# A change to a kernel

A Trainium2 kernel in Tile. Each change is traced through the code before it is run; then its result is given, and at the end why.

## The inputs

From the reference program:

~~~python
D_MODEL = 2048
BATCH = 1
SEQ = 512
DEPTH = 1
MIX_WIDTH = D_MODEL
ATTN_WIDTH = MIX_WIDTH // 2
SSM_WIDTH = MIX_WIDTH - ATTN_WIDTH
ATTN_HEAD_DIM = 128
ATTN_HEADS = ATTN_WIDTH // ATTN_HEAD_DIM
MOBA_BLOCK = 256
MOBA_TOPK = 3
Q_CHUNK = 32
SSM_HEAD_DIM = 64
SSM_HEADS = SSM_WIDTH // SSM_HEAD_DIM
SSM_GROUPS = 2
SSM_HEADS_PER_GROUP = SSM_HEADS // SSM_GROUPS
SSM_STATE = 128
SSM_CONV = 4
SSD_CHUNK = 128
XBC_WIDTH = SSM_WIDTH + 2 * SSM_GROUPS * SSM_STATE
IN_COLS = 3 * ATTN_WIDTH + SSM_WIDTH + XBC_WIDTH + SSM_HEADS
SPLIT_POINTS = (ATTN_WIDTH, 2 * ATTN_WIDTH, 3 * ATTN_WIDTH,
                3 * ATTN_WIDTH + SSM_WIDTH, 3 * ATTN_WIDTH + SSM_WIDTH + XBC_WIDTH)
D_FF = 5632
FFN_CONV = 3
EPS = 1e-6
kernel_name = "hymba_moba_ssd_convglu"
_drawn_inputs = setup_inputs
def setup_inputs(seed: int = 0) -> dict:
    key = jax.random.key(seed)
    ks = jax.random.split(key, 17)
    def nrm(k, shape, scale):
        return jax.random.normal(k, shape, jnp.float32) * scale
    x = nrm(ks[0], (BATCH, SEQ, D_MODEL), 1.0)
    norm1_w = 1.0 + nrm(ks[1], (DEPTH, D_MODEL), 0.02)
    w_in = nrm(ks[2], (DEPTH, D_MODEL, IN_COLS), D_MODEL ** -0.5)
    q_norm_w = 1.0 + nrm(ks[3], (DEPTH, ATTN_HEAD_DIM), 0.02)
    k_norm_w = 1.0 + nrm(ks[4], (DEPTH, ATTN_HEAD_DIM), 0.02)
    ssm_conv_w = nrm(ks[5], (DEPTH, SSM_CONV, XBC_WIDTH), SSM_CONV ** -0.5)
    ssm_conv_b = nrm(ks[6], (DEPTH, XBC_WIDTH), 0.02)
    dt0 = jnp.exp(jax.random.uniform(ks[7], (DEPTH, SSM_HEADS), jnp.float32,
                                     minval=math.log(1e-3), maxval=math.log(1e-1)))
    dt_bias = dt0 + jnp.log(-jnp.expm1(-dt0))
    a_log = jnp.log(jax.random.uniform(ks[8], (DEPTH, SSM_HEADS), jnp.float32, minval=1.0, maxval=16.0))
    d_skip = 1.0 + nrm(ks[9], (DEPTH, SSM_HEADS), 0.1)
    ssm_norm_w = 1.0 + nrm(ks[10], (DEPTH, SSM_WIDTH), 0.02)
    w_out = nrm(ks[11], (DEPTH, MIX_WIDTH, D_MODEL), MIX_WIDTH ** -0.5)
    norm2_w = 1.0 + nrm(ks[12], (DEPTH, D_MODEL), 0.02)
    w_up = nrm(ks[13], (DEPTH, D_MODEL, 2 * D_FF), D_MODEL ** -0.5)
    ffn_conv_w = nrm(ks[14], (DEPTH, FFN_CONV, 2 * D_FF), FFN_CONV ** -0.5)
    ffn_conv_b = nrm(ks[15], (DEPTH, 2 * D_FF), 0.02)
    w_down = nrm(ks[16], (DEPTH, D_FF, D_MODEL), D_FF ** -0.5)
    return {"x": x, "norm1_w": norm1_w, "w_in": w_in, "q_norm_w": q_norm_w, "k_norm_w": k_norm_w,
            "ssm_conv_w": ssm_conv_w, "ssm_conv_b": ssm_conv_b, "dt_bias": dt_bias, "a_log": a_log,
            "d_skip": d_skip, "ssm_norm_w": ssm_norm_w, "w_out": w_out, "norm2_w": norm2_w,
            "w_up": w_up, "ffn_conv_w": ffn_conv_w, "ffn_conv_b": ffn_conv_b, "w_down": w_down}
def setup_inputs(seed=0):
    import zlib
    import numpy as np
    out = dict(_drawn_inputs(seed))
    spreads = {}
    factors = {'norm1_w': 2.95,
     'q_norm_w': 8.0,
     'k_norm_w': 8.0,
     'ssm_conv_b': 3.015,
     'ssm_norm_w': 4.67,
     'norm2_w': 4.558,
     'ffn_conv_b': 4.542,
     'd_skip': 24.324}
    for name, (base, spread) in spreads.items():
        noise = np.random.default_rng([zlib.crc32(name.encode()), seed]).standard_normal(out[name].shape)
        drawn = base * np.exp(spread * noise) if base else spread * noise
        out[name] = __import__('jax').numpy.asarray(drawn.astype(out[name].dtype))
    for name, factor in factors.items():
        out[name] = (out[name] * factor).astype(out[name].dtype)
    return out
~~~

## The kernel

This version passes the check below. Parts that the changes do not touch are left out, as marked.

~~~python
import math
from contextlib import ExitStack
import concourse.bass as bass
import concourse.tile as tile
from concourse import mybir
from concourse._compat import with_exitstack
import concourse._compat as _compat
def _warn_once_fixed(msg, *args, **kwargs):
    kwargs.pop("level", None)
    pass
_compat.warn_once_per_call_stack = _warn_once_fixed
_compat.log.warn_once_per_call_stack = _warn_once_fixed
try:
    import concourse.bass as _b
    _b.log.warn_once_per_call_stack = _warn_once_fixed
except Exception:
    pass
F32 = mybir.dt.float32
F32R = mybir.dt.float32r
BF = mybir.dt.bfloat16
AF = mybir.ActivationFunctionType
OP = mybir.AluOpType
AX = mybir.AxisListType
D = 2048
S = 512
NK = D // 128
DH = 128
NH = 8
FF = 5632
NF = FF // 128
EPS = 1e-6
W_OFF, X_OFF, F_OFF = 20, 36, 4
HALF = 288
NEG = -1e30
# ... lines 35 to 39 left out
NPC = _n
_PC["fcw"], _PC["fcb"], NPF = 0, 264, 352
OT = [x for j in range(8) for x in (j, j + 8)]
PASSES = [(0, 7), (7, 8), (15, 7)]
KT1, KT3, K11, KT2, K21, K22, KT4 = range(7)
PLACE = [4, 5, 0, 6, 2, 3, 7]
KIND = {"P5": KT1, "P7": KT3, "P1": K11, "P6": KT2, "P2": K21, "P3": K22, "P4": KT4}
def plan():
    L = []
    def fm(c0):
        L.extend(("fm", c0, h) for h in range(2))
    XB = 4096
# ... lines 52 to 54 left out
    def pair(p):
        h = 2 * p
        fm(h * DH), fm(1024 + h * DH), fm(h * DH + DH)
        L.extend(("v", p, k) for k in range(0, NK, 4))
        fm(1024 + h * DH + DH)
# ... lines 60 to 66 left out
OK_ORDER = list(range(8, 16)) + list(range(8))
def layout(x, norm1_w, w_in, q_norm_w, k_norm_w, ssm_conv_w, ssm_conv_b, dt_bias, a_log,
# ... lines 69 to 72 left out
    W = w_in[0].reshape(NK, 128, -1)
    def pack(blk):
        return blk.transpose(1, 0, 2).reshape(128, -1)
# ... lines 76 to 92 left out
    first = [np.concatenate([Wo[OK_ORDER[k:k + 2], :, t] for t in OT[:4]], axis=2) for k in range(0, NK, 2)]
# ... lines 94 to 96 left out
    wu = c(Wu.transpose(4, 3, 0, 2, 1, 5).reshape(-1, 128, 1024))
# ... lines 98 to 100 left out
    pf = np.zeros((128, NPF), x.dtype)
    def put(name, arr, pp=pp):
        pp[:, _PC[name]:_PC[name] + arr.shape[1]] = arr
    put("nw1", norm1_w[0].reshape(16, 128).T)
# ... lines 105 to 116 left out
    def __init__(self, eng, key, clk):
        self.eng, self.key, self.clk = eng, key, clk
# ... lines 119 to 135 left out
    def __getattr__(self, name):
        fn = getattr(self.eng, name)
        def call(out, *args, **kw):
            c = self.clk
            t = c[self.key]
            if c["last"][0] != self.key and self.key != "pe":
                t = max(t, c["last"][1])
            c[self.key] = t + self.cost(name, out, args)
            c["last"] = (self.key, c[self.key])
            return fn(out, *args, **kw)
        return call
@with_exitstack
def body(ctx, tc, xT, wi, wz, wo, wu, wd0, wd1, wd2, pp, pf, outT, dbg={}):
    nc = tc.nc
    clk = {"pe": 0.0, "act": 0.0, "dve": 0.0, "pool": 0.0, "last": ("pe", 0.0)}
    V, A_, T, G = (Paced(e, k, clk) for e, k in
                   ((nc.vector, "dve"), (nc.scalar, "act"), (nc.tensor, "pe"), (nc.gpsimd, "pool")))
    consts = ctx.enter_context(tc.tile_pool(name="consts", bufs=1))
    pstack = ExitStack()
    psum = pstack.enter_context(tc.tile_pool(name="psum", bufs=4, space=bass.MemoryType.PSUM))
    dram = ctx.enter_context(tc.tile_pool(name="scratch", bufs=1, space=bass.MemoryType.DRAM))
    ab, cw, work = ExitStack(), ExitStack(), ExitStack()
    wpool = ab.enter_context(tc.tile_pool(name="w", bufs=3))
    abp = ab.enter_context(tc.tile_pool(name="ab", bufs=1))
    cpool = cw.enter_context(tc.tile_pool(name="c", bufs=1, side="right"))
    wk = work.enter_context(tc.tile_pool(name="work", bufs=1, side="right"))
    ctx.enter_context(tc.manual_schedule())
    def acc_tile():
        return psum.tile([128, 512], F32, name="acc", bufs=5)
    def sm_tile():
        return psum.tile([128, 512], F32, name="sm", bufs=3)
    RW = 1024
    BEHIND = 2.5
    pieces = []
    raw_q = []
    state = {"dma": 0, "split": 0}
    def add_chunk(src, width, cuts, uses):
        ci = len(raw_q)
        raw_q.append((src, width))
        o = 0
        for w, u in zip(cuts, uses):
            pieces.append((ci, o, w, u))
            o += w
    raws, his, ready = {}, {}, {}
    def issue_dma(upto):
        while state["dma"] <= min(upto, len(raw_q) - 1):
            ci = state["dma"]
            src, width = raw_q[ci]
            r = wpool.tile([128, RW], F32, name="raw")
            if ci == 0:
                nc.sync.dma_start(r[:, :512], src[:, :512])
                nc.sync.dma_start(r[:, 512:width], src[:, 512:])
            else:
                nc.sync.dma_start(r[:, :width], src)
            raws[ci] = r
            state["dma"] += 1
    def issue_split(upto):
        while state["split"] <= min(upto, len(pieces) - 1):
# ... lines 194 to 196 left out
            h, l = (wpool.tile([128, 640], F32R, name=n)[:, W_OFF:] for n in ("hi", "lo"))
# ... lines 198 to 208 left out
    def dump(n, ap):
        if n in dbg:
            nc.sync.dma_start(dbg[n], ap)
    A, B = ([abp.tile([128, S + 64], F32R, name="%s%d" % (n, k))[:, X_OFF:X_OFF + S] for k in range(NK)]
            for n in "AB")
    C = [cpool.tile([128, S], F32, name=f"C{k}") for k in range(NK)]
    par = consts.tile([128, NPC], F32, name="par")
    identf = consts.tile([128, 128], F32, name="identf")
    identb = consts.tile([128, 128], BF, name="identb")
    tri = consts.tile([128, 128], F32, name="tri")
    ones = consts.tile([128, 128], F32, name="ones")
    maskb = consts.tile([128, 256], BF, name="maskb")
    rbc = consts.tile([128, S], F32, name="rbc")
    rstd = consts.tile([128, 4], F32, name="rstd")
    epsms = consts.tile([128, 4], F32, name="epsms")
    nhalf = consts.tile([128, 8], F32, name="nhalf")
    ebase = consts.tile([128, 1], F32, name="ebase")
    ea_log = consts.tile([128, 16], F32, name="ea_log")
    def pc(name, i=0, n=1):
        o = _PC[name] + i
        return (p2["par"] if name[0] == "f" else par)[:, o:o + n]
    def make_consts():
# ... lines 231 to 242 left out
        V.memset(maskb[:, 128:], NEG)
    def stat_mm(ssq, p=None):
        p = sm_tile() if p is None else p
        for t in range(4):
            T.matmul(p[:, t:t + 1], ssq[:, t * 128:(t + 1) * 128], ones[:, 0:1], start=True, stop=True)
        V.tensor_scalar(rstd, p[:, 0:4], 1.0 / D, EPS, op0=OP.mult, op1=OP.add)
    def stat_bc(p=None):
        p = sm_tile() if p is None else p
        for t in range(4):
            T.transpose(p[:, t * 128:(t + 1) * 128], rstd[:, t:t + 1].to_broadcast([128, 128]), identf)
        A_.activation(rbc, p, AF.Copy)
    def g_norm1(ssq):
        yield
        stat_mm(ssq)
        V.tensor_scalar(epsms, rstd, EPS, None, op0=OP.mult)
        G.tensor_tensor(rstd, rstd, nhalf[:, 0:4], op=OP.pow)
        G.tensor_tensor(ea_log, ebase.to_broadcast([128, 16]), pc("alog", 0, 16), op=OP.pow)
        yield
        stat_bc()
        st["n1"] = True
    def tmp():
        return wk.tile([128, 516], F32, name="t", bufs=5)
    u_t = wk.tile([128, 516], F32, name="u")
    st = {}
    gens = []
    def spawn(g, urgent=False):
        step([g, 0.0, urgent, 0])
    def step(e):
# ... lines 271 to 286 left out
        elif say == "later":
            e[2] = False
    def advance(force=False):
        for e in list(gens):
            e[3] += 1
            ready_ = clk["pe"] >= e[1]
            if force or (e[2] and (ready_ or e[3] > 1)) or \
                    (ready_ and max(clk["act"], clk["dve"]) < clk["pe"] + BEHIND):
                step(e)
    locks = set()
    def lock(n):
        while n in locks:
            yield
        locks.add(n)
    def ssm_group(g):
        return dict(xs=wk.tile([128, 4, 512], F32, name="xs"),
                    Bf=wk.tile([128, S], F32, name="Bf"), Bt=wk.tile([128, 4, 128], F32, name="Bt"),
                    Cf=wk.tile([128, S], F32, name="Cf"), sz=wk.tile([128, 4, 512], F32, name="sz"))
# ... lines 305 to 326 left out
    dtr = wk.tile([128, 4, 16], F32, name="dtr")
    loga = wk.tile([128, 4, 16], F32, name="loga")
    def g_dt():
# ... lines 330 to 332 left out
        xde = wk.tile([128, 512], F32, name="xde")
        na, e, s, s2, q = (xde[:, i * 64:(i + 1) * 64] for i in range(5))
# ... lines 335 to 338 left out
        V.tensor_scalar(s, e, 2.0, None, op0=OP.add)
        V.reciprocal(s, s)
        V.tensor_tensor(s, e, s, op=OP.mult)
        V.tensor_tensor(s2, s, s, op=OP.mult)
# ... lines 343 to 345 left out
        V.scalar_tensor_tensor(q, q, 1.0, s, op0=OP.add, op1=OP.mult)
        V.tensor_scalar(d, d, 0.0, None, op0=OP.max)
        V.scalar_tensor_tensor(d, q, 2.0, d, op0=OP.mult, op1=OP.add)
# ... lines 349 to 351 left out
    def g_ssm(g, sg):
# ... lines 353 to 355 left out
        acs = wk.tile([128, 4, 8], F32, name="acs")
        ex = wk.tile([128, 3, 4, 8], F32, name="ex")
        la = wk.tile([128, 4, 8], F32, name="la")
# ... lines 359 to 367 left out
        V.tensor_tensor(fl(1), fl(2), fl(0), op=OP.subtract)
        A_.activation(ex, ex, AF.Exp)
        h = wk.tile([128, 512], F32, name="h")
        yield
        pr = sm_tile()
        T.transpose(pr[:32, :128], acs.rearrange("p a b -> p (a b)"), identf)
        row = wk.tile([32, 128], F32, name="row")
        V.tensor_copy(row, pr[:32, :128])
        drow = dram.tile([4, 8, 128], F32, name="drow%d" % g)
# ... lines 377 to 386 left out
        for c in range(4):
            cs = slice(c * 128, (c + 1) * 128)
            E = [wk.tile([128, 4, 128], F32, name="E", bufs=2) for _ in range(2)]
# ... lines 390 to 399 left out
            xdt = wk.tile([128, 512], F32, name="xdt")
            xde = wk.tile([128, 512], F32, name="xde")
# ... lines 402 to 412 left out
            y = wk.tile([128, 512], F32, name="y")
# ... lines 414 to 432 left out
            ss = wk.tile([128, 1], F32, name="ss", bufs=2)
# ... lines 434 to 446 left out
    def g_q(acc, hd):
        qh = wk.tile([128, S], F32R, name="qh", bufs=2)
        ql = wk.tile([128, S], F32R, name="ql", bufs=2)
        A_.activation(qh, acc, AF.Copy, scale=pc("qw"))
# ... lines 451 to 455 left out
        scq = wk.tile([128, 4], F32, name="scq", bufs=3)
# ... lines 457 to 463 left out
    def g_head(acc, hd):
        kt = wk.tile([128, S], F32, name="kt")
        A_.activation(kt, acc, AF.Copy, scale=pc("kw"))
# ... lines 467 to 469 left out
        rk = wk.tile([128, 4], F32, name="rk", bufs=2)
# ... lines 471 to 480 left out
        kh = wk.tile([128, S], F32R, name="kh")
        kl = wk.tile([128, S], F32R, name="kl")
        V.tensor_tensor(kt, kt, p, op=OP.mult)
        A_.activation(kh, kt, AF.Copy)
        V.tensor_tensor(kl, kt, kh.bitcast(F32), op=OP.subtract)
        qh, ql = hd["q"]
        for half in range(2):
# ... lines 488 to 490 left out
            Pt = [wk.tile([128, 512], F32, name="P", bufs=2) for _ in range(nb_)]
            def pv(i):
                return Pt[i][:, :w] if half else Pt[0][:, i * 256:(i + 1) * 256]
            ps = [sm_tile() for _ in range(nb_)]
            def sv(i):
                return ps[i][:, :w] if half else ps[0][:, i * 256:(i + 1) * 256]
            mx = wk.tile([128, 2], F32, name="mx", bufs=2)
            sm = wk.tile([128, 2], F32, name="sum", bufs=2)
            nb = wk.tile([128, 2], F32, name="nb", bufs=2)
# ... lines 500 to 522 left out
            ph = wk.tile([128, 4, 256], F32R, name="PTh")
            pl = wk.tile([128, 4, 256], F32R, name="PTl")
# ... lines 525 to 547 left out
        st["head%d" % hd["i"]] = True
    def mm3(out, ah, al, bh, bl, first, last):
        T.matmul(out, ah, bh, start=first, stop=False)
        T.matmul(out, ah, bl, start=False, stop=False)
        T.matmul(out, al, bh, start=False, stop=last)
    def fm_uses(R, k0, nks, nk_tot, box, done):
        uses = []
        for nk in nks:
            def use(h, l, k0=k0, nk=nk):
                if k0 == 0:
                    box["acc"] = acc_tile()
                for kk in range(nk):
                    k = k0 + kk
                    rh, rl = R(k)
                    mm3(box["acc"], h[:, kk * 128:(kk + 1) * 128], l[:, kk * 128:(kk + 1) * 128], rh, rl,
                        k == 0, k == nk_tot - 1)
                if k0 + nk == nk_tot:
                    done(box["acc"])
# ... lines 566 to 568 left out
    def wide_use(R, k, box, done, pre=None):
        def use(h, l):
            if pre is not None:
                pre(k)
            if k == 0:
                box["acc"] = [acc_tile() for _ in range(4)]
            rh, rl = R(k)
            for t in range(4):
                ts_ = slice(t * 128, (t + 1) * 128)
                mm3(box["acc"][t], h[:, ts_], l[:, ts_], rh, rl, k == 0, k == NK - 1)
                if k == NK - 1:
                    done(t, box["acc"][t])
        return use
    def tok_use(k0, nk, cols, box, done):
        pitch = HALF if cols == 264 else cols
        def use(h, l):
# ... lines 585 to 600 left out
    XR = lambda k: (A[k], B[k])
    ssq_box = {}
    def load_x(k):
        t = tmp()[:, :S]
        nc.sync.dma_start(t, xT[k])
        ssq_box[k] = t
    def prep_x(k):
        t = ssq_box[k]
        A_.activation(A[k], t, AF.Copy, scale=pc("nw1", k))
        V.scalar_tensor_tensor(B[k], t, pc("nw1", k), A[k].bitcast(F32), op0=OP.mult, op1=OP.subtract)
    def sq_x(k):
        t = ssq_box.pop(k)
        if k == 0:
            ssq_box["s"] = wk.tile([128, S], F32, name="y")
            A_.activation(ssq_box["s"], t, AF.Square)
        else:
            A_.activation(t, t, AF.Square)
            V.tensor_tensor(ssq_box["s"], ssq_box["s"], t, op=OP.add)
    sgs = {}
    ii = [0, 0]
    def next_src(kind):
        j = 1 if kind == "z0" else 0
        src = (wz if j else wi)[ii[j]]
        ii[j] += 1
        return src
    def add_fm(done):
        box = {}
        for h in range(2):
            add_chunk(next_src("fm"), 1024, [512, 512], fm_uses(XR, 8 * h, [4, 4], NK, box, done))
    def conv_done(g, kind, ci, fi=0):
        def done(acc):
            if g not in sgs:
                sgs[g] = ssm_group(g)
            spawn(g_conv(acc, ci, sgs[g], kind, fi), True)
        return done
    def wide(done, srcs, R, pre=None, tok=False):
        box = {}
        for k in range(0, NK, 2):
            mk = (lambda kk: tok_use(kk, 1, 512, box, done)) if tok else \
                 (lambda kk: wide_use(R, kk, box, done, pre))
            add_chunk(srcs(k), 1024, [512, 512], [mk(k), mk(k + 1)])
    def first_pre(k):
        if k + 4 < NK:
            load_x(k + 4)
        if k + 3 < NK:
            prep_x(k + 3)
            sq_x(k + 3)
        if k == NK - 2:
            spawn(g_norm1(ssq_box["s"]), True)
    first_acc = {}
    def g_first():
        while "n1" not in st:
            yield
        for t in range(4):
            spawn(g_conv(first_acc[t], t, sgs[0], "xs", t), True)
            yield
            yield
    def done_first(t, acc):
        first_acc[t] = acc
        if t == 3:
            sgs[0] = ssm_group(0)
            spawn(g_first(), True)
# ... lines 663 to 681 left out
        box = {}
        for k in range(0, NK, 2):
            add_chunk(next_src("z0"), 528, [528], [tok_use(k, 2, 264, box, z0_done(half))])
    def add_pair(p):
        pr = {}
# ... lines 687 to 690 left out
        box, vb = {}, {}
        def v_done(t, acc):
            if t == 0:
                vb["v"] = (wk.tile([128, 4, 256], F32R, name="vh"), wk.tile([128, 4, 256], F32R, name="vl"))
            vh, vl = vb["v"]
            A_.activation(vh[:, t, :], acc[:, :256], AF.Copy, scale=rstd[:, t:t + 1])
            V.scalar_tensor_tensor(vl[:, t, :], acc[:, :256], rstd[:, t:t + 1], vh[:, t, :].bitcast(F32),
                                   op0=OP.mult, op1=OP.subtract)
            if t == 3:
                pr["v"] = vb["v"]
# ... lines 701 to 710 left out
    def z1_done(t, acc):
        A_.activation(sgs[1]["sz"][:, t, :], acc, AF.Silu, scale=rstd[:, t:t + 1])
        if t == 3:
            st["sz1"] = True
            spawn(g_ssm(1, sgs[1]))
    wide(z1_done, lambda k: next_src("wide"), XR, tok=True)
    add_pair(2)
    add_pair(3)
    def split_mix(i):
        k = OK_ORDER[i]
        name = "ssm%d" % ((k - 8) // 4) if k >= 8 else "head%d" % k
        while name not in st:
            advance(True)
        dump("mix%d" % k, C[k])
        A_.activation(A[i], C[k], AF.Copy)
        V.tensor_tensor(B[i], C[k], A[i].bitcast(F32), op=OP.subtract)
    p2 = {}
    def phase2():
        while gens:
            advance(True)
        work.close()
        cw.close()
        p2["cmb"] = ctx.enter_context(tc.tile_pool(name="cmb", bufs=1, side="right"))
        p2["kinds"] = [None] * 7
        for t in (KT1, KT3, K11, KT2, K21):
            p2["kinds"][t] = cmb_tile(t)
        p2["pool"] = work.enter_context(tc.tile_pool(name="work2", bufs=1, side="right"))
        p2["ssq"] = rbc
    def cmb_tile(t):
        pool = p2["cmb"] if t < K22 else p2["cmb2"]
        c = pool.tile([128, 4096 + 64], F32R, name="cmb%d" % t)[:, F_OFF:F_OFF + 4096]
        return c.rearrange("p (a b c) -> p a b c", a=2, b=8)
    x2d = [dram.tile([128, S], F32, name="x2d%d" % j) for j in range(NK)]
    xd = dram.tile([128, 8, 2, 256], F32, name="xd")
    xin = {}
    def load_xin(i):
        xin[i] = p2["pool"].tile([128, S], F32, name="xin", bufs=5)
        nc.sync.dma_start(xin[i], xT[OT[i]])
    def sums(E, g, part=None):
        if part != 1:
            E.tensor_tensor(g[:, 4:6, :], g[:, 1:4:2, :], g[:, 0:2, :], op=OP.subtract)
        if part != 0:
            E.tensor_tensor(g[:, 6, :], g[:, 3, :], g[:, 4, :], op=OP.subtract)
            E.tensor_tensor(g[:, 7, :], g[:, 2, :], g[:, 6, :], op=OP.subtract)
    def square(t, i):
        if i == 0:
            A_.activation(p2["ssq"], t, AF.Square)
        else:
            q = p2["pool"].tile([128, S], F32, name="sq")
            A_.activation(q, t, AF.Square)
            V.tensor_tensor(p2["ssq"], p2["ssq"], q, op=OP.add)
    def g_x2(acc, i):
        if "pool" not in p2:
            phase2()
            for n in range(4):
                load_xin(n)
        j = OT[i]
        t = t_ = xin.pop(i)
        V.tensor_tensor(t, acc, t, op=OP.add)
        if i % 2 == 0:
            p2["g%d" % (i // 2)] = p2["pool"].tile([128, 8, 256], F32, name="gx", bufs=2)
        g = p2["g%d" % (i // 2)]
        yield
        dump("x2_%d" % j, t)
        o = 2 * (i % 2)
        A_.activation(g[:, o:o + 2, :].rearrange("p a b -> p (a b)"), t, AF.Copy, scale=pc("nw2", j))
        nc.sync.dma_start(x2d[j], t)
        if i + 4 < NK:
            load_xin(i + 4)
        if i % 2 == 0:
            square(t, i)
            return
        yield
        for n, ts in enumerate(((KT1, K11), (KT2, K21, KT3))):
            sums(V, g, n)
            for t in ts:
                o = p2["kinds"][t][:, :, i // 2, :]
                A_.activation(o[:, 0], g[:, PLACE[t], :], AF.Copy)
                V.tensor_tensor(o[:, 1], g[:, PLACE[t], :], o[:, 0].bitcast(F32), op=OP.subtract)
        nc.sync.dma_start(xd[:, i // 2], g[:, 3:8:4, :])
        square(t_, i)
    last_acc = []
    MR = lambda k: (A[k], B[k])
    out_start = len(pieces)
    wide(lambda t, acc: spawn(g_x2(acc, t)), lambda k: wo[k // 2], MR)
    for i in range(4, NK):
        box = {}
        for h in range(2):
            add_chunk(wo[8 + (i - 4) * 2 + h], 1024, [512, 512],
                      fm_uses(MR, 8 * h, [4, 4], NK, box, lambda acc, i=i: spawn(g_x2(acc, i)) if i < NK - 1 else last_acc.append(acc)))
    load_x(0)
    nc.sync.dma_start(par, pp)
    issue_dma(0)
    for k in range(1, 4):
        load_x(k)
    make_consts()
    A_.activation(nhalf[:, 7:8], nhalf[:, 7:8], AF.Copy)
    warm = psum.tile([128, 512], F32, name="acc", bufs=5)
    for _ in range(10):
        T.matmul(warm[:, :128], ones, ones, start=True, stop=True)
    V.memset(u_t[:, 0:3], 0.0)
    prep_x(0)
# ... lines 813 to 821 left out
    for j in range(NK):
        mix_at.setdefault(j - (3 if j < 14 else 2), []).append(j)
    for i, (ci, o, w, use) in enumerate(pieces):
        issue_dma(ci + 3)
        clk["pe"] = max(clk["pe"], ready.get(i, 0.0))
        use(*his.pop(i))
        issue_split(i + 3)
        for j in mix_at.get(i - out_start, ()):
            split_mix(j)
        advance()
    while gens:
        advance(True)
    ab.close()
    ve, se, pe, po, sy = nc.vector, nc.scalar, nc.tensor, nc.gpsimd, nc.sync
    lp = ctx.enter_context(tc.tile_pool(name="w2", bufs=1, reuse_waits="tile"))
    p2["par"] = lp.tile([128, NPF], F32, name="par2")
    sy.dma_start(p2["par"], pf)
    def side_tile(pool, shape, name, bufs=1):
        return pool.tile([128] + shape, F32, name=name, bufs=bufs)
    groups = []
    up_kinds = p2["kinds"]
    for i in range(NF):
        groups.append(dict(ph="up", i=i, n=8, kinds=up_kinds,
                           src={"11": wu[4 * i], "12": wu[4 * i + 1], "21": wu[4 * i + 2], "22": wu[4 * i + 3]}))
    for p, (f, n) in enumerate(PASSES):
        kinds = [None] * 7
        for m in range(NK // 2):
            w = (wd0, wd1, wd2)[p][m]
            groups.append(dict(ph="down", p=p, m=m, n=n, kinds=kinds,
                               src={"11": w[0], "12": w[1], "21": w[2], "22": w[3]}))
    items, pos = [], {}
    def put(gi, *names):
        for x in names:
            if 0 <= gi < len(groups):
                pos[gi, x] = len(items)
                items.append((gi, x))
    for gi in range(len(groups) + 1):
        for d, x in ((0, "P5"), (1, "P3"), (0, "P1"), (1, "P4"), (0, "P6"), (0, "P2"), (0, "P7")):
            put(gi - d, x)
    raw, chain, parts = {}, {}, {}
    cols = lambda gi: groups[gi]["n"] * 128
    def load(gi, name):
        if name == "21":
            r = lp.tile([128, 1024], F32, name="rawb", bufs=2)
        else:
            r = lp.tile([128, 1024], F32, name="rawa", bufs=4)
        sy.dma_start(r[:, :cols(gi)], groups[gi]["src"][name[:2]])
        raw[gi, name] = r
    def add(gi, name):
        n = cols(gi)
        if name == "s3":
            r = raw[gi, "21"][:, :n]
            po.tensor_tensor(r, raw[gi, "11"][:, :n], r, op=OP.subtract)
            return
        if name == "s1":
            chain[gi] = lp.tile([128, 1024], F32, name="s", bufs=2)
            ve.tensor_tensor(chain[gi][:, :n], raw[gi, "21"][:, :n], raw.pop((gi, "22"))[:, :n], op=OP.add)
            return
        s_ = chain[gi][:, :n]
        if name == "s2":
            ve.tensor_tensor(s_, s_, raw[gi, "11"][:, :n], op=OP.subtract)
        else:
            ve.tensor_tensor(s_, raw[gi, "12"][:, :n], s_, op=OP.subtract)
    SOURCE = {"P1": "11", "P2": "12", "P4": "22b", "P7": "21"}
    def split(k):
        if k >= len(items):
            return
        gi, x = items[k]
        n = cols(gi)
        src = raw[gi, SOURCE[x]] if x in SOURCE else chain[gi]
        h = lp.tile([128, 1024 + 64], F32R, name="hi2", bufs=3)[:, F_OFF:F_OFF + 1024]
        se.activation(h[:, :n], src[:, :n], AF.Copy)
        parts[k] = (h, src)
    def split_lo(k):
        if k >= len(items):
            return
        n = cols(items[k][0])
        h, src = parts[k]
        l = lp.tile([128, 1024 + 64], F32R, name="lo2", bufs=2)[:, F_OFF:F_OFF + 1024]
        ve.tensor_tensor(l[:, :n], src[:, :n], h[:, :n].bitcast(F32), op=OP.subtract)
        parts[k] = (h, l)
    events, after = {}, {}
    def at(slot, fn, *args, where=events):
        where.setdefault(slot, []).append(lambda: fn(*args))
    for gi in range(len(groups)):
        p5, p1 = pos[gi, "P5"], pos[gi, "P1"]
        p6 = pos[gi, "P6"]
        at(p5 - 8, load, gi, "21"), at(p5 - 8, load, gi, "22")
        at(p1 - 7, load, gi, "11"), at(pos[gi, "P2"] - 7, load, gi, "12"), at(pos[gi, "P4"] - 6, load, gi, "22b")
        if gi:
            at(p5 - 3 if gi > 1 else 1, add, gi, "s1", where=after)
            at(p5 - 3 if gi > 1 else 1, add, gi, "s3", where=after)
        else:
            at(-5, add, gi, "s1"), at(0, add, gi, "s3", where=after)
        at(max(p5 - 1, p6 - 4), add, gi, "s2"), at(pos[gi, "P3"] - 3, add, gi, "s4")
    gd = [dram.tile([128, n, 8, 256], F32, name="gd%d" % p) for p, (f, n) in enumerate(PASSES)]
    lds = []
    b_list = []
    def b_load(k):
        if k >= len(b_list):
            return
        p, t, h = b_list[k]
        m = PASSES[p][1] - 4 if h else 4
        if k < 2:
            ld = side_tile(lp, [4, 256], "acc_s", 2)
        else:
            ld = side_tile(box["pool"], [4, 256], "ld", box["depth"])
        sy.dma_start(ld[:, :m, :], gd[p][:, 4 * h:4 * h + m, PLACE[t], :])
        lds.append(ld)
    def b_split(k):
        p, t, h = b_list[k]
        ph = [g for g in groups if g["ph"] == "down" and g["p"] == p][0]["kinds"]
        m = PASSES[p][1] - 4 if h else 4
        if h == 0:
            ph[t] = cmb_tile(t)
        ld = lds.pop(0)
        hi, lo = (ph[t][:, x, 4 * h:4 * h + m, :] for x in range(2))
        se.activation(hi, ld[:, :m, :], AF.Copy)
        (po if h else ve).tensor_tensor(lo, ld[:, :m, :], hi.bitcast(F32), op=OP.subtract)
    def down_pool():
        up_stack.close()
        box["pool"] = ctx.enter_context(tc.tile_pool(name="down", bufs=1, side="right", reuse_waits="tile"))
        box["depth"] = 6
    for p in range(len(PASSES)):
        g0 = NF + 8 * p
        base = pos[g0 - 1, "P5"]
        slots = [1, 2, 3, 4, 5, 6, 7, 8, 9, 10, 10, 11, 12, 13]
        k0 = len(b_list)
        b_list += [(p, t, h) for t in (KT1, K11, KT2, K21, KT3, K22, KT4) for h in range(2)]
        early = 6
        for q in range(14):
            at(base + slots[q], b_split, k0 + q, where=after)
        for q in range(14):
            at(base - 9 + q if q < early else base + slots[q - (6 if p else 4)] + 1, b_load, k0 + q)
        if p == 0:
            at(base + 19, down_pool, where=after)
    x_ld = []
    def x_load(n):
        if n < 4:
            x_ld.append(side_tile(box["pool"], [4, 256], "ld", 4))
            sy.dma_start(x_ld[n], xd[:, 4 * (n % 2):4 * (n % 2) + 4, n // 2, :])
    def x_split(n):
        t, h = (K22, KT4)[n // 2], n % 2
        if h == 0:
            up_kinds[t] = cmb_tile(t)
        o = up_kinds[t][:, :, 4 * h:4 * h + 4, :]
        se.activation(o[:, 0], x_ld[n], AF.Copy)
        ve.tensor_tensor(o[:, 1], x_ld[n], o[:, 0].bitcast(F32), op=OP.subtract)
        x_load(n + 3)
    for n, slot in enumerate((2, 4, 5, 6)):
        at(slot, x_split, n)
    box = {}
    pds = [[dram.tile([128, 2, S], F32, name="pd%d_%d" % (p, m)) for m in range(8)] for p in range(2)]
    def down_after(g, x):
        X, a = g["X"], g["acc"]
        lo, hi = slice(0, 256), slice(256, 512)
        src, row, half, op = {"P1": (X[:, lo], 0, lo, OP.add), "P6": (X[:, lo], 0, hi, OP.add),
                              "P7": (X[:, lo], 1, hi, OP.add), "P4": (X[:, lo], 1, lo, OP.add),
                              "P5": (X[:, hi], 1, hi, OP.add), "P3": (X[:, hi], 0, hi, OP.add),
                              "P2": (g.get("Y"), 0, lo, OP.add)}[x]
        if x == "P2":
            src = src[:, lo]
        ve.tensor_tensor(a[:, row, half], src, a[:, row, half], op=op)
        if g is groups[-1]:
            done = {"P7": (1, hi), "P3": (0, slice(0, S)), "P4": (1, lo)}.get(x)
            if done:
                sy.dma_start(outT[2 * g["m"] + done[0]][:, done[1]], a[:, done[0], done[1]])
        elif x == "P4":
            m, p = g["m"], g["p"]
            dst = pds[p][m] if p < 2 else outT[2 * m:2 * m + 2].rearrange("t p s -> p t s")
            at(pos[groups.index(g), "P4"] + 1, sy.dma_start, dst, a)
    def up_after(g, x):
        X, i = g["X"], g["i"]
        ug, uv = box["ug%d" % (i % 2)], box["uv%d" % (i % 2)]
        if x in ("P1", "P6", "P5"):
            g[x] = side_tile(box["pool"], [256], "c" + x, 2 if x == "P5" else 1)
            se.activation(g[x], X[:, 256:] if x == "P5" else X[:, :256], AF.Copy)
        elif x == "P2":
            ve.tensor_tensor(ug[:, 2:258], g["Y"][:, :256], g["P1"], op=OP.add)
        elif x == "P7":
            ve.tensor_tensor(uv[:, 258:514], X[:, :256], g["P5"], op=OP.add)
        elif x == "P3":
            ve.tensor_tensor(ug[:, 258:514], X[:, 256:], g["P6"], op=OP.add)
        else:
            ve.tensor_tensor(uv[:, 2:258], X[:, :256], rbc[:, :256], op=OP.mult)
            up_side(i, ug, uv)
    def up_side(i, ug, uv):
        pool = box["pool"]
        tt = {}
        def conv(u, ci, name, n):
            if n == 0:
                tt[name] = side_tile(pool, [S], name)
                se.activation(tt[name], u[:, 2:514], AF.Identity, bias=pc("fcb", ci), scale=pc("fcw", ci * 3 + 2))
            ve.scalar_tensor_tensor(tt[name], u[:, n:n + S], pc("fcw", ci * 3 + n), tt[name],
                                    op0=OP.mult, op1=OP.add)
        def val0():
            conv(uv, NF + i, "tv", 0)
            se.activation(tt["tg"], tt["tg"], AF.Silu)
        def last():
            if i % 2 == 0:
                box["gt"] = side_tile(pool, [8, 256], "gt")
            o = 2 * (i % 2)
            po.tensor_tensor(box["gt"][:, o:o + 2, :].rearrange("p a b -> p (a b)"), tt["tg"], tt["tv"], op=OP.mult)
        def t_sums(n):
            sums(po, box["gt"], n)
            if n:
                pr = i // 2
                p = max(q for q in range(3) if PASSES[q][0] <= pr)
                at(t0 + (11 if i < NF - 1 else 9), sy.dma_start, gd[p][:, pr - PASSES[p][0]], box["gt"])
        t0 = pos[i, "P4"]
        for d, fn in ((0, lambda: ve.tensor_tensor(ug[:, 2:514], ug[:, 2:514], rbc, op=OP.mult)),
                      (1, lambda: ve.tensor_tensor(uv[:, 258:514], uv[:, 258:514], rbc[:, 256:], op=OP.mult)),
                      (3, lambda: conv(ug, i, "tg", 0)), (4, lambda: conv(ug, i, "tg", 1)), (5, val0),
                      (6, lambda: conv(uv, NF + i, "tv", 1)), (6, last)):
            at(t0 + d, fn, where=after)
        if i % 2:
            at(t0 + 7, t_sums, 0, where=after), at(t0 + (10 if i < NF - 1 else 7), t_sums, 1, where=after)
    def down_acc(gi):
        g = groups[gi]
        m, p = g["m"], g["p"]
        if gi < NF + 2:
            a = g["acc"] = side_tile(lp, [2, S], "acc_s", 2)
        else:
            a = g["acc"] = side_tile(box["pool"], [2, S], "acc", 4)
        if p == 0:
            for j in range(2):
                sy.dma_start(a[:, j, :], x2d[2 * m + j])
        else:
            sy.dma_start(a, pds[p - 1][m])
    for gi, g in enumerate(groups):
        if g["ph"] == "down":
            p5 = pos[gi, "P5"]
            at(p5 - 2 if gi == NF else p5 - 5 if gi == NF + 1 else p5 - 2 if gi == NF + 2 else p5 - 6, down_acc, gi,
               where=after)
    up_stack = ExitStack()
    def start_up():
        work.close()
        p2["cmb2"] = ctx.enter_context(tc.tile_pool(name="cmb2", bufs=1, side="right", reuse_waits="tile"))
        box["pool"] = up_stack.enter_context(tc.tile_pool(name="up", bufs=1, side="right", reuse_waits="tile"))
        box["depth"] = 4
        for n in ("ug0", "uv0", "ug1", "uv1"):
            box[n] = box["pool"].tile([128, 516], F32, name=n)
            ve.memset(box[n][:, 0:2], 0.0)
        x_load(0), x_load(1), x_load(2)
    at(2, lambda: stat_mm(p2["ssq"], box["ps"].tile([128, 512], F32, name="y")))
    at(3, lambda: G.tensor_tensor(rstd, rstd, nhalf[:, 0:4], op=OP.pow))
    at(4, lambda: stat_bc(box["ps"].tile([128, 512], F32, name="y")))
    def run(slot, where=events):
        for fn in where.pop(slot, ()):
            fn()
    def step_slot(slot):
        run(slot)
        if slot > -2:
            split_lo(slot + 2)
        run(slot, after)
        split(slot + 3)
    for slot in range(min(events), -3):
        run(slot)
    step_slot(-3)
    split_lo(0)
    spawn(g_x2(last_acc[0], NK - 1))
    while gens:
        advance(True)
    pstack.close()
    box["ps"] = ctx.enter_context(tc.tile_pool(name="psum2", bufs=4, space=bass.MemoryType.PSUM,
                                               reuse_waits="tile"))
    step_slot(-2), step_slot(-1)
    for k, (gi, x) in enumerate(items):
        g = groups[gi]
        if x == "P5":
            g["X"] = box["ps"].tile([128, 512], F32, name="x")
        if x == "P2":
            g["Y"] = box["ps"].tile([128, 512], F32, name="y")
        out = g["Y"][:, :256] if x == "P2" else g["X"][:, 256:] if x in ("P5", "P3") else g["X"][:, :256]
        h, l = parts.pop(k)
        bk = g["kinds"][KIND[x]]
        n = g["n"]
        fresh = x in ("P5", "P2")
        for part in ((range(n - 1), range(n - 1, n)) if k < 2 else (range(n),)):
            for q in part:
                w = h[:, q * 128:(q + 1) * 128]
                pe.matmul(out, w, bk[:, 0, q, :], start=fresh and q == 0, stop=False, skip_group_check=True)
                pe.matmul(out, w, bk[:, 1, q, :], start=False, stop=False, skip_group_check=True)
            for q in part:
                pe.matmul(out, l[:, q * 128:(q + 1) * 128], bk[:, 0, q, :], start=False, stop=q == n - 1,
                          skip_group_check=True)
        if k == 0:
            start_up()
        (up_after if g["ph"] == "up" else down_after)(g, x)
        step_slot(k)
    for slot in sorted(events):
        run(slot)
_DRAM = ["xT", "wi", "wz", "wo", "wu", "wd0", "wd1", "wd2", "pp", "pf"]
def kernel(**inputs):
# ... lines 1116 to 1118 left out
    from concourse.bass_utils import run_bass_kernel_spmd as _run
    nc = _bacc.Bacc("TRN2", target_bir_lowering=False, num_devices=1, dynamic_dma_scratch_size=1024)
    arrays = layout(**{k: _np.asarray(v) for k, v in inputs.items()})
    args = [nc.dram_tensor(n, arrays[n].shape, mybir.dt.from_np(arrays[n].dtype), kind="ExternalInput").ap()
            for n in _DRAM]
    args.append(nc.dram_tensor("outT", (NK, 128, S), F32, kind="ExternalOutput").ap())
# ... lines 1125 to 1130 left out
~~~

## The check

Each version is built for the chip and then run in the instruction-level simulator with its race detector on. The run must end, and the outputs must be finite and agree with the reference within bounds. A version can fail by a data race, a semaphore race, a deadlock, NaN or inf, wrong values, a read of memory that it has not written, or a refusal by the build. The simulator fills memory that was never written with NaN and refuses most reads of bytes that still belong to an earlier tile. Tile gives a tile its slot at its first write; tiles of one tag take their slots in the order in which the code first writes them, while other ready work may be reordered; a deadlock over slots is found when the kernel is built.

## Change 1, to the kernel above

~~~diff
--- before.py
+++ after.py
@@ -777,19 +777,24 @@
         nc.sync.dma_start(x2d[j], t)
         if i + 4 < NK:
             load_xin(i + 4)
+        if i == NK - 6:
+            for n in range(2):
+                first.append(p2["pool"].tile([128, 1024], F32, name="first", bufs=2))
+                nc.sync.dma_start(first[n], wu[n])
         if i % 2 == 0:
             square(t, i)
             return
         yield
-        for n, ts in enumerate(((KT1, K11), (KT2, K21, KT3))):
-            sums(V, g, n)
+        for n, ts in ((2, (K11, K21)), (0, (KT1,)), (1, (KT2, KT3))):
+            if n < 2:
+                sums(V, g, n)
             for t in ts:
                 o = p2["kinds"][t][:, :, i // 2, :]
                 A_.activation(o[:, 0], g[:, PLACE[t], :], AF.Copy)
                 V.tensor_tensor(o[:, 1], g[:, PLACE[t], :], o[:, 0].bitcast(F32), op=OP.subtract)
         nc.sync.dma_start(xd[:, i // 2], g[:, 3:8:4, :])
         square(t_, i)
-    last_acc = []
+    last_acc, first = [], []
     MR = lambda k: (A[k], B[k])
     out_start = len(pieces)
     wide(lambda t, acc: spawn(g_x2(acc, t)), lambda k: wo[k // 2], MR)
@@ -840,6 +845,7 @@
         return pool.tile([128] + shape, F32, name=name, bufs=bufs)
     groups = []
     up_kinds = p2["kinds"]
+    up_n = 8
     for i in range(NF):
         groups.append(dict(ph="up", i=i, n=8, kinds=up_kinds,
                            src={"11": wu[4 * i], "12": wu[4 * i + 1], "21": wu[4 * i + 2], "22": wu[4 * i + 3]}))
@@ -855,9 +861,13 @@
             if 0 <= gi < len(groups):
                 pos[gi, x] = len(items)
                 items.append((gi, x))
-    for gi in range(len(groups) + 1):
-        for d, x in ((0, "P5"), (1, "P3"), (0, "P1"), (1, "P4"), (0, "P6"), (0, "P2"), (0, "P7")):
-            put(gi - d, x)
+    put(0, "P1", "P2", "P5", "P6")
+    put(1, "P1"), put(0, "P7"), put(1, "P5"), put(0, "P3", "P4")
+    for gi in range(1, len(groups)):
+        last = gi == len(groups) - 1
+        put(gi, "P6", "P2", *(("P7", "P3") if last else ("P3", "P7")))
+        put(gi + 1, "P1", "P5")
+        put(gi, "P4")
     raw, chain, parts = {}, {}, {}
     cols = lambda gi: groups[gi]["n"] * 128
     def load(gi, name):
@@ -888,7 +898,7 @@
             return
         gi, x = items[k]
         n = cols(gi)
-        src = raw[gi, SOURCE[x]] if x in SOURCE else chain[gi]
+        src = first[k] if k < 2 else raw[gi, SOURCE[x]] if x in SOURCE else chain[gi]
         h = lp.tile([128, 1024 + 64], F32R, name="hi2", bufs=3)[:, F_OFF:F_OFF + 1024]
         se.activation(h[:, :n], src[:, :n], AF.Copy)
         parts[k] = (h, src)
@@ -897,7 +907,7 @@
             return
         n = cols(items[k][0])
         h, src = parts[k]
-        l = lp.tile([128, 1024 + 64], F32R, name="lo2", bufs=2)[:, F_OFF:F_OFF + 1024]
+        l = lp.tile([128, 1024 + 64], F32R, name="lo2", bufs=3)[:, F_OFF:F_OFF + 1024]
         ve.tensor_tensor(l[:, :n], src[:, :n], h[:, :n].bitcast(F32), op=OP.subtract)
         parts[k] = (h, l)
     events, after = {}, {}
@@ -907,13 +917,15 @@
         p5, p1 = pos[gi, "P5"], pos[gi, "P1"]
         p6 = pos[gi, "P6"]
         at(p5 - 8, load, gi, "21"), at(p5 - 8, load, gi, "22")
-        at(p1 - 7, load, gi, "11"), at(pos[gi, "P2"] - 7, load, gi, "12"), at(pos[gi, "P4"] - 6, load, gi, "22b")
+        at(p1 - 6, load, gi, "11"), at(pos[gi, "P2"] - 7, load, gi, "12"), at(pos[gi, "P4"] - 6, load, gi, "22b")
         if gi:
-            at(p5 - 3 if gi > 1 else 1, add, gi, "s1", where=after)
-            at(p5 - 3 if gi > 1 else 1, add, gi, "s3", where=after)
+            at(p5 - 3, add, gi, "s1", where=after)
+            at(p5 - 3, add, gi, "s3", where=after)
+            at(p5 - 1, add, gi, "s2")
         else:
             at(-5, add, gi, "s1"), at(0, add, gi, "s3", where=after)
-        at(max(p5 - 1, p6 - 4), add, gi, "s2"), at(pos[gi, "P3"] - 3, add, gi, "s4")
+            at(0, add, gi, "s2", where=after)
+        at(pos[gi, "P3"] - 3, add, gi, "s4")
     gd = [dram.tile([128, n, 8, 256], F32, name="gd%d" % p) for p, (f, n) in enumerate(PASSES)]
     lds = []
     b_list = []
@@ -941,24 +953,24 @@
     def down_pool():
         up_stack.close()
         box["pool"] = ctx.enter_context(tc.tile_pool(name="down", bufs=1, side="right", reuse_waits="tile"))
-        box["depth"] = 6
+        box["depth"] = 5
     for p in range(len(PASSES)):
         g0 = NF + 8 * p
-        base = pos[g0 - 1, "P5"]
+        base = pos[g0 - 1, "P1"]
         slots = [1, 2, 3, 4, 5, 6, 7, 8, 9, 10, 10, 11, 12, 13]
         k0 = len(b_list)
-        b_list += [(p, t, h) for t in (KT1, K11, KT2, K21, KT3, K22, KT4) for h in range(2)]
-        early = 6
+        b_list += [(p, t, h) for t in (K11, KT1, KT2, K21, K22, KT3, KT4) for h in range(2)]
+        early = 5
         for q in range(14):
             at(base + slots[q], b_split, k0 + q, where=after)
         for q in range(14):
-            at(base - 9 + q if q < early else base + slots[q - (6 if p else 4)] + 1, b_load, k0 + q)
+            at(base - 6 + q if q < early else base + slots[q - (5 if p else 3)] + 1, b_load, k0 + q)
         if p == 0:
-            at(base + 19, down_pool, where=after)
+            at(base + 17, down_pool, where=after)
     x_ld = []
     def x_load(n):
         if n < 4:
-            x_ld.append(side_tile(box["pool"], [4, 256], "ld", 4))
+            x_ld.append(side_tile(box["pool"], [4, 256], "ld", 3))
             sy.dma_start(x_ld[n], xd[:, 4 * (n % 2):4 * (n % 2) + 4, n // 2, :])
     def x_split(n):
         t, h = (K22, KT4)[n // 2], n % 2
@@ -977,9 +989,9 @@
         lo, hi = slice(0, 256), slice(256, 512)
         src, row, half, op = {"P1": (X[:, lo], 0, lo, OP.add), "P6": (X[:, lo], 0, hi, OP.add),
                               "P7": (X[:, lo], 1, hi, OP.add), "P4": (X[:, lo], 1, lo, OP.add),
-                              "P5": (X[:, hi], 1, hi, OP.add), "P3": (X[:, hi], 0, hi, OP.add),
+                              "P5": (g.get("Z"), 1, hi, OP.add), "P3": (g.get("Z"), 0, hi, OP.add),
                               "P2": (g.get("Y"), 0, lo, OP.add)}[x]
-        if x == "P2":
+        if x in ("P2", "P3", "P5"):
             src = src[:, lo]
         ve.tensor_tensor(a[:, row, half], src, a[:, row, half], op=op)
         if g is groups[-1]:
@@ -991,20 +1003,20 @@
             dst = pds[p][m] if p < 2 else outT[2 * m:2 * m + 2].rearrange("t p s -> p t s")
             at(pos[groups.index(g), "P4"] + 1, sy.dma_start, dst, a)
     def up_after(g, x):
-        X, i = g["X"], g["i"]
+        X, i = g["X"][:, :256], g["i"]
         ug, uv = box["ug%d" % (i % 2)], box["uv%d" % (i % 2)]
         if x in ("P1", "P6", "P5"):
             g[x] = side_tile(box["pool"], [256], "c" + x, 2 if x == "P5" else 1)
-            se.activation(g[x], X[:, 256:] if x == "P5" else X[:, :256], AF.Copy)
+            se.activation(g[x], g["Z"][:, :256] if x == "P5" else X, AF.Copy)
         elif x == "P2":
             ve.tensor_tensor(ug[:, 2:258], g["Y"][:, :256], g["P1"], op=OP.add)
         elif x == "P7":
-            ve.tensor_tensor(uv[:, 258:514], X[:, :256], g["P5"], op=OP.add)
+            ve.tensor_tensor(uv[:, 258:514], X, g["P5"], op=OP.add)
         elif x == "P3":
-            ve.tensor_tensor(ug[:, 258:514], X[:, 256:], g["P6"], op=OP.add)
+            ve.tensor_tensor(ug[:, 258:514], g["Z"][:, :256], g["P6"], op=OP.add)
+            up_side(i, ug, uv)
         else:
-            ve.tensor_tensor(uv[:, 2:258], X[:, :256], rbc[:, :256], op=OP.mult)
-            up_side(i, ug, uv)
+            ve.tensor_tensor(uv[:, 2:258], X, rbc[:, :256], op=OP.mult)
     def up_side(i, ug, uv):
         pool = box["pool"]
         tt = {}
@@ -1027,15 +1039,15 @@
             if n:
                 pr = i // 2
                 p = max(q for q in range(3) if PASSES[q][0] <= pr)
-                at(t0 + (11 if i < NF - 1 else 9), sy.dma_start, gd[p][:, pr - PASSES[p][0]], box["gt"])
-        t0 = pos[i, "P4"]
-        for d, fn in ((0, lambda: ve.tensor_tensor(ug[:, 2:514], ug[:, 2:514], rbc, op=OP.mult)),
-                      (1, lambda: ve.tensor_tensor(uv[:, 258:514], uv[:, 258:514], rbc[:, 256:], op=OP.mult)),
-                      (3, lambda: conv(ug, i, "tg", 0)), (4, lambda: conv(ug, i, "tg", 1)), (5, val0),
-                      (6, lambda: conv(uv, NF + i, "tv", 1)), (6, last)):
+                at(t0 + (13 if i < NF - 1 else 11), sy.dma_start, gd[p][:, pr - PASSES[p][0]], box["gt"])
+        t0 = pos[i, "P3"]
+        for d, fn in ((1, lambda: ve.tensor_tensor(ug[:, 2:514], ug[:, 2:514], rbc, op=OP.mult)),
+                      (3, lambda: ve.tensor_tensor(uv[:, 258:514], uv[:, 258:514], rbc[:, 256:], op=OP.mult)),
+                      (3, lambda: conv(ug, i, "tg", 0)), (5, lambda: conv(ug, i, "tg", 1)), (6, val0),
+                      (8, lambda: conv(uv, NF + i, "tv", 1)), (8, last)):
             at(t0 + d, fn, where=after)
         if i % 2:
-            at(t0 + 7, t_sums, 0, where=after), at(t0 + (10 if i < NF - 1 else 7), t_sums, 1, where=after)
+            at(t0 + 9, t_sums, 0, where=after), at(t0 + (11 if i < NF - 1 else 9), t_sums, 1, where=after)
     def down_acc(gi):
         g = groups[gi]
         m, p = g["m"], g["p"]
@@ -1050,61 +1062,68 @@
             sy.dma_start(a, pds[p - 1][m])
     for gi, g in enumerate(groups):
         if g["ph"] == "down":
-            p5 = pos[gi, "P5"]
-            at(p5 - 2 if gi == NF else p5 - 5 if gi == NF + 1 else p5 - 2 if gi == NF + 2 else p5 - 6, down_acc, gi,
-               where=after)
+            p1 = pos[gi, "P1"]
+            at(p1 - 3 if gi == NF or gi == NF + 2 else p1 - 6, down_acc, gi, where=after)
     up_stack = ExitStack()
     def start_up():
         work.close()
         p2["cmb2"] = ctx.enter_context(tc.tile_pool(name="cmb2", bufs=1, side="right", reuse_waits="tile"))
         box["pool"] = up_stack.enter_context(tc.tile_pool(name="up", bufs=1, side="right", reuse_waits="tile"))
-        box["depth"] = 4
+        box["depth"] = 3
         for n in ("ug0", "uv0", "ug1", "uv1"):
             box[n] = box["pool"].tile([128, 516], F32, name=n)
             ve.memset(box[n][:, 0:2], 0.0)
         x_load(0), x_load(1), x_load(2)
-    at(2, lambda: stat_mm(p2["ssq"], box["ps"].tile([128, 512], F32, name="y")))
+    at(2, lambda: stat_mm(p2["ssq"], box["ps"].tile([128, 512], F32, name="y", bufs=2)))
     at(3, lambda: G.tensor_tensor(rstd, rstd, nhalf[:, 0:4], op=OP.pow))
-    at(4, lambda: stat_bc(box["ps"].tile([128, 512], F32, name="y")))
+    at(4, lambda: stat_bc(box["ps"].tile([128, 512], F32, name="y", bufs=2)))
     def run(slot, where=events):
         for fn in where.pop(slot, ()):
             fn()
     def step_slot(slot):
         run(slot)
-        if slot > -2:
+        if slot > 0:
             split_lo(slot + 2)
         run(slot, after)
         split(slot + 3)
     for slot in range(min(events), -3):
         run(slot)
-    step_slot(-3)
-    split_lo(0)
+    step_slot(-3), step_slot(-2), step_slot(-1)
+    split_lo(0), split_lo(1), split_lo(2)
     spawn(g_x2(last_acc[0], NK - 1))
     while gens:
         advance(True)
     pstack.close()
-    box["ps"] = ctx.enter_context(tc.tile_pool(name="psum2", bufs=4, space=bass.MemoryType.PSUM,
+    box["ps"] = ctx.enter_context(tc.tile_pool(name="psum2", bufs=3, space=bass.MemoryType.PSUM,
                                                reuse_waits="tile"))
-    step_slot(-2), step_slot(-1)
+    def product(k, part):
+        gi, x = items[k]
+        g = groups[gi]
+        if part[0] == 0:
+            if x == "P1":
+                g["X"] = box["ps"].tile([128, 512], F32, name="x")
+            if x == "P5":
+                g["Z"] = box["ps"].tile([128, 512], F32, name="z")
+            if x == "P2":
+                g["Y"] = box["ps"].tile([128, 512], F32, name="y", bufs=2)
+        out = g[{"P2": "Y", "P5": "Z", "P3": "Z"}.get(x, "X")][:, :256]
+        h, l = parts[k]
+        bk = g["kinds"][KIND[x]]
+        n = g["n"]
+        fresh = x in ("P1", "P2", "P5")
+        for q in part:
+            w = h[:, q * 128:(q + 1) * 128]
+            pe.matmul(out, w, bk[:, 0, q, :], start=fresh and q == 0, stop=False, skip_group_check=True)
+            pe.matmul(out, w, bk[:, 1, q, :], start=False, stop=False, skip_group_check=True)
+        for q in part:
+            pe.matmul(out, l[:, q * 128:(q + 1) * 128], bk[:, 0, q, :], start=False, stop=q == n - 1,
+                      skip_group_check=True)
+    n0 = up_n - 1
+    product(0, range(n0)), product(1, range(n0))
     for k, (gi, x) in enumerate(items):
         g = groups[gi]
-        if x == "P5":
-            g["X"] = box["ps"].tile([128, 512], F32, name="x")
-        if x == "P2":
-            g["Y"] = box["ps"].tile([128, 512], F32, name="y")
-        out = g["Y"][:, :256] if x == "P2" else g["X"][:, 256:] if x in ("P5", "P3") else g["X"][:, :256]
-        h, l = parts.pop(k)
-        bk = g["kinds"][KIND[x]]
-        n = g["n"]
-        fresh = x in ("P5", "P2")
-        for part in ((range(n - 1), range(n - 1, n)) if k < 2 else (range(n),)):
-            for q in part:
-                w = h[:, q * 128:(q + 1) * 128]
-                pe.matmul(out, w, bk[:, 0, q, :], start=fresh and q == 0, stop=False, skip_group_check=True)
-                pe.matmul(out, w, bk[:, 1, q, :], start=False, stop=False, skip_group_check=True)
-            for q in part:
-                pe.matmul(out, l[:, q * 128:(q + 1) * 128], bk[:, 0, q, :], start=False, stop=q == n - 1,
-                          skip_group_check=True)
+        product(k, range(n0, up_n) if k < 2 else range(g["n"]))
+        parts.pop(k)
         if k == 0:
             start_up()
         (up_after if g["ph"] == "up" else down_after)(g, x)
~~~

### Trace

1. The hunks, in order.
- g_x2: two new `first` tiles (2 × 4 KiB, pool work2) loaded from wu[0] and wu[1] at i = 10. The kind splits run in the order K11, K21, KT1, KT2, KT3.
- Item order: P1 leads each group. Groups 0 and 1 get a special start.
- split: items 0 and 1 read `first`. lo2 goes from 2 to 3 buffers.
- Loads and adds: "11" moves to p1-6. s1, s2 and s3 are re-slotted.
- b_list, b_load, b_split: new order, base and depths. down_pool moves to base+17.
- PSUM: tag z is new; x 3, z 3, y 2.
- up_side: called at P3, with t0 = P3 and new offsets for ug, uv, tg, tv and gt.
- Prologue: three step_slots, then split_lo 0 to 2, then product(0) and product(1) over q 0..6.

2. Positions. `put(0, "P1", "P2", "P5", "P6")` gives 0, 1, 2, 3. Then (1,P1)=4, (0,P7)=5, (1,P5)=6, (0,P3)=7, (0,P4)=8. The loop at gi=1 gives P6=9, P2=10, P3=11, P7=12, (2,P1)=13, (2,P5)=14, (1,P4)=15. For gi ≥ 2: P1=7gi-1, P5=7gi, P6=7gi+2, P2=7gi+3, P3=7gi+4, P7=7gi+5, P4=7gi+8. P3 is therefore 7, 11, 18, 25: groups 0 and 1 are only 4 slots apart.

3. PSUM. Does an accumulation lose its bits? X takes P1, P6, P7, P4, fresh at P1; Z takes P5, P3, fresh at P5; Y takes P2. Each is its own bank, and 3+3+2 = 8 banks. The Trainium skill (PSUM) says a first matmul clears its whole bank's bits; no other group shares these banks. The start flag stays on `q == 0`, so the second part of product(0) adds. Values copied at P1, P6 and P5 match the old sums. Closed.

4. `first`. Item 0 is (0,P1), source "11" = wu[0]; item 1 is (0,P2), source "12" = wu[1]. Both DMAs are written at i=10, before split(0). work.close() comes in start_up at k=0, after split_lo(0) and split_lo(1). Contents and lifetime hold.

5. Space, in bytes per partition. Phase with work2: w 27648, A and B 73728, cmb 83200, work2 10240+2048+16384+8192 = 36864, consts near 4544: 225984 plus par. The limit is about 229376-1024 = 228352. Up phase: lp 68480, cmb and cmb2 116480, up about 36992, consts 4544: 226496 plus par. The old up phase was about 226240 plus par and fitted, so growth is 256. NPC is in left-out lines; a few hundred columns fit.

6. Chain for group 0. s1 at -5, split(2) (P5) at -1, split_lo(2) before slot 0, s2 in `after` 0, split(3) (P6) right after, its lo at 1, s4 at 4, split(7) (P3) at 4. Every reader precedes the overwriting add. Group gi ≥ 2: s1 at P5-3, P5 lo at P5-2, s2 at P5-1, P6 split at P5-1, lo at P5, s4 at P5+1. Consistent.

7. rawa, 4 buffers. Steady order is 22, 11, 22b, 12, each taking the place of the same kind one group earlier; the last reads precede. At the start, 12(1) is requested at slot 3 while 12(0), 22(1), 11(1) and 22b(0) are live. Can that hang? 22(1) is freed by s1 in `after` 3 and 12(0) by s4 in slot 4, both on Vector, and neither needs 12(1). It only waits.

8. hi2 and lo2. Three of each exist before the loop; split(3) comes after product(0) completes in the code, and split_lo(k+2) reuses lo k-1. Sound.

9. Down inputs, p=0: base = 300. K11 splits at 301 and 302 against last use 300 and next use 307; KT1 303/304 against 301 and 308; KT4 312/313 against 309 and 316. The first two loads, into acc_s, are read by 302; down_acc(44) comes at 304. ld with depth 3 reloads one slot after each split. The gt DMA of group 43 is at 305+11 = 316, before down_pool in `after` 317. Holds.

10. up_side buffers. `tt[name] = side_tile(pool, [S], name)` has bufs=1, so tg and tv have one slot each. Offsets from t0: tg written at +3, second conv +5, val0 (tv write and Silu) +6, tv's second conv and `last` at +8. For a spacing of 7 the next tg is written at +10, after +8. For groups 0 and 1 the spacing is 4: group 0 has tg at 10, val0 at 13, last at 15; group 1 writes tg at 11+3 = 14. So the code writes tg(1) at slot 14 while tg(0) still has a reader at slot 15: `po.tensor_tensor(box["gt"]..., tt["tg"], tt["tv"], op=OP.mult)`.

11. Is that a wait or a cycle? At 14, ACT's `se.activation(tt[name], u[:, 2:514], ...)` for tg(1) needs tg(0) released, hence needs `last` of group 0 on Pool. `last` needs tv(0)'s second conv, `conv(uv, NF + i, "tv", 1)`, on Vector at slot 15. Vector's slot 14 already holds the scalar_tensor_tensor that updates tg(1), which needs the ACT write. The Trainium skill (TensorE queue depths) states VectorE and ScalarE are strict FIFO. With the written order per engine: tg(1) on ACT waits for Pool, Pool for Vector's slot 15, Vector's slot 14 for ACT. That is a cycle. Only moving Vector's slot-15 conv ahead of its slot-14 conv breaks it.

12. Can such a move happen? `ctx.enter_context(tc.manual_schedule())` covers the body and the kernel places work by slot, which points to the written order being kept; what the builder does exactly is not printed. Other ready work may in general be reordered, and the tv conv is ready, so this stays the open point. Old code used t0 = P4, at 8 and 15, spacing 7, and had no such overlap.

13. Other single buffers. cP1(0) is read at 1 and rewritten at 4; cP6(0) is read at 7 and rewritten at 9. tv(1) is first written at 17, after 15. ug and uv alternate by parity. uv's low half comes at P4 ≤ t0+4, before +6. These close.

14. rbc doubles as p2["ssq"]: read by stat_mm at 2, overwritten by stat_bc at 4, first used as the scale in slot 8. Safe.

15. Weighing: arithmetic, PSUM, space and the down phase close. The one fault is the tg slot between groups 0 and 1 at slots 14 and 15, a cycle among ACT, Pool and Vector on the written order. The forecast is a deadlock found at build, with a pass possible if the builder may hoist the tv conv.

Verdict before the run: it deadlocks (chance of passing: 30 in 100).

### Result

The version deadlocked.

~~~text
DeadlockException: Deadlock detected!
Tile tg_7665 (needed by I-7666, InstActivation from kernel.py::1026) is waiting for a slot of tag 'tg' (without tag= or offset=, a tile's tag is its name) of pool 'up' (bufs=1); all of that tag's slots are held by tg_7525.
Tile rawa_7762 (needed by I-7763, InstDMACopy from kernel.py::878) is waiting for a slot of tag 'rawa' (without tag= or offset=, a tile's tag is its name) of pool 'w2' (bufs=4); all of that tag's slots are held by rawa_7520, rawa_7623, rawa_7660, rawa_7729.
If the tiles on a line above must be live at the same time, raise bufs= for their tag or give some of them another tag.
  line 1144, in kernel: with _tile.TileContext(nc) as tc:
~~~

## Trying a fix

Steps 10 and 11 found this: tg_7665, for the activation I-7666 in slot 14, needs the one slot held by tg_7525, whose last reader stands in slot 15. The rawa_7762 load waits behind it: it needs a slot whose reader follows that activation on ScalarE.

~~~diff
--- before.py
+++ after.py
@@ -1041,5 +1041,5 @@
                 p = max(q for q in range(3) if PASSES[q][0] <= pr)
                 at(t0 + (13 if i < NF - 1 else 11), sy.dma_start, gd[p][:, pr - PASSES[p][0]], box["gt"])
-        t0 = pos[i, "P3"]
+        t0 = pos[i, "P3"] + (i == 1)
         for d, fn in ((1, lambda: ve.tensor_tensor(ug[:, 2:514], ug[:, 2:514], rbc, op=OP.mult)),
                       (3, lambda: ve.tensor_tensor(uv[:, 258:514], uv[:, 258:514], rbc[:, 256:], op=OP.mult)),
~~~

Group 1 writes tg in slot 15, where the functions of group 0 were registered first, so its multiply is written before the new tile. Group 1 then finishes tg and tv in slot 20, before group 2 writes tg in slot 21. Its gt copy goes out in slot 25, before slot 26 takes a new gt. No bytes are added. The left-out width of par and a later fault hidden by this one remain the risks. Chance of passing: 84 in 100.

The patched version passed the check.

The run confirms that one later slot for group 1's side chain breaks the cycle; the patched version was not run on a chip. It mends the order that the checker refused and adds no buffer. It moves the side chain one slot later for group 1 alone; the change otherwise stands. From group 2 on, P3 comes at least 7 slots after the P3 before it, so no other place needs the shift.

## Why change 1 failed

The rule is the check's own: a tile takes its slot at its first write, so with bufs=1 every reader of the earlier tile must be able to run before that write. Work that such a reader needs must not stand, on a queue whose written order is kept, behind work that needs the new tile.

Before the change t0 was P4, at 8 and 15: `last` came at 14 and the next tg at 18.

On a chip. The build stops while the instructions are being ordered, so no program exists and nothing reaches a chip.

The trace in hindsight. The forecast was right. Steps 10 and 11 decided it. Step 2 overstates: its formulas for gi ≥ 2 fail for P3, P7 and P4 of the last group, where P7 comes before P3 and P4 follows at once, which does not touch this fault. Step 12 left open whether the builder may hoist the tv conv, resting on a guess about `manual_schedule()`; the deadlock shows that the builder did not hoist it. The patched version, which changes only group 1's t0, also agrees with the clearances in steps 3 to 9, 13 and 14, as far as this check reaches.

To carry over. When a reordering brings groups closer together or stretches the life of a tile, recompute for each tag of n buffers the last read of a tile against the first write of the tile n places later, with the work that the last read needs, for the start-up groups as well as the steady ones.
